# A change to a kernel

A Trainium2 kernel in Tile. Each change is traced through the code before it is run; then its result is given, and at the end why.

## The inputs

From the reference program:

~~~python
D_MODEL = 1024
BATCH = 1
SEQ = 256
DEPTH = 2
GRID_W = 64
CTX_LEN = 256
HEAD_DIM = 64
N_MIXERS = 4
GROUP_W = D_MODEL // N_MIXERS
MIX_W = N_MIXERS * GROUP_W
A_HEADS = GROUP_W // HEAD_DIM
A_KV_HEADS = A_HEADS // 2
WINDOW = 128
WIN_BLOCK = 128
B_HEADS = GROUP_W // HEAD_DIM
NB_ROWS = 8
NB_COLS = 16
NB_KEY_COLS = 2 * NB_COLS
CONV_W = 3
D_HEADS = GROUP_W // HEAD_DIM
SCAN_CHUNK = 64
LB_FLOOR = 1e-20
ROPE_THETA = 10000.0
AXIS_DIM = HEAD_DIM // 2
PEER_HEADS = 8
PEER_NKEYS = 128
PEER_EXPERTS = PEER_NKEYS * PEER_NKEYS
PEER_DQ = D_MODEL // 4
PEER_TOPK = 16
PEER_TOKEN_BLOCK = 128
N_MOD = 6
EPS = 1e-6
MASK_VALUE = -1e30
SPLIT_SIZES = (A_HEADS * HEAD_DIM, A_KV_HEADS * HEAD_DIM, A_KV_HEADS * HEAD_DIM,
               B_HEADS * HEAD_DIM, B_HEADS * HEAD_DIM, B_HEADS * HEAD_DIM,
               GROUP_W, GROUP_W, GROUP_W,
               GROUP_W, GROUP_W, GROUP_W, GROUP_W, GROUP_W)
IN_W = sum(SPLIT_SIZES)
_drawn_inputs = setup_inputs
def setup_inputs(seed: int = 0) -> dict:
    key = jax.random.key(seed)
    ks = jax.random.split(key, 21)
    nrm = lambda k, shape, s: jax.random.normal(k, shape, jnp.float32) * s
    return {
        'x': nrm(ks[0], (BATCH, SEQ, D_MODEL), 1.0),
        'c': nrm(ks[1], (BATCH, D_MODEL), 1.0),
        'ctx': nrm(ks[2], (BATCH, CTX_LEN, D_MODEL), 1.0),
        'c_ctx': nrm(ks[3], (D_MODEL,), 1.0),
        'w_mod': nrm(ks[4], (DEPTH, D_MODEL, N_MOD * D_MODEL), 0.5 * D_MODEL ** -0.5),
        'b_mod': nrm(ks[5], (DEPTH, N_MOD * D_MODEL), 0.02),
        'norm_mix': 1.0 + nrm(ks[6], (DEPTH, D_MODEL), 0.02),
        'norm_ffn': 1.0 + nrm(ks[7], (DEPTH, D_MODEL), 0.02),
        'w_in': nrm(ks[8], (DEPTH, D_MODEL, IN_W), D_MODEL ** -0.5),
        'conv_w': nrm(ks[9], (DEPTH, CONV_W, GROUP_W), CONV_W ** -0.5),
        'attn_sink': nrm(ks[10], (DEPTH, A_HEADS), 0.5),
        'na_rpb': nrm(ks[11], (DEPTH, B_HEADS, 2 * NB_ROWS - 1, 2 * NB_COLS - 1), 0.1),
        'lb_logits': nrm(ks[12], (DEPTH, GROUP_W), 0.5),
        'group_norm': 1.0 + nrm(ks[13], (DEPTH, MIX_W), 0.02),
        'w_out': nrm(ks[14], (DEPTH, MIX_W, D_MODEL), MIX_W ** -0.5),
        'peer_wq': nrm(ks[15], (DEPTH, D_MODEL, PEER_HEADS * PEER_DQ), D_MODEL ** -0.5),
        'peer_k1': nrm(ks[16], (DEPTH, PEER_NKEYS, PEER_DQ // 2), (PEER_DQ // 2) ** -0.5),
        'peer_k2': nrm(ks[17], (DEPTH, PEER_NKEYS, PEER_DQ // 2), (PEER_DQ // 2) ** -0.5),
        'peer_u': nrm(ks[18], (DEPTH, PEER_EXPERTS, D_MODEL), D_MODEL ** -0.5),
        'peer_v': nrm(ks[19], (DEPTH, PEER_EXPERTS, D_MODEL), PEER_HEADS ** -0.5),
        'final_norm': 1.0 + nrm(ks[20], (D_MODEL,), 0.02),
    }
def setup_inputs(seed=0):
    import zlib
    import numpy as np
    out = dict(_drawn_inputs(seed))
    spreads = {}
    factors = {'norm_mix': 4.002,
     'norm_ffn': 4.656,
     'attn_sink': 8.0,
     'na_rpb': 8.0,
     'group_norm': 4.936,
     'final_norm': 2.962}
    for name, (base, spread) in spreads.items():
        noise = np.random.default_rng([zlib.crc32(name.encode()), seed]).standard_normal(out[name].shape)
        drawn = base * np.exp(spread * noise) if base else spread * noise
        out[name] = jnp.asarray(drawn.astype(out[name].dtype))
    for name, factor in factors.items():
        out[name] = (out[name] * factor).astype(out[name].dtype)
    return out
~~~

## The kernel

This version passes the check below. Parts that the changes do not touch are left out, as marked.

~~~python
import math
from contextlib import ExitStack
import numpy as np
import concourse.bass as bass
import concourse.tile as tile
from concourse import mybir
F32 = mybir.dt.float32
F32R = mybir.dt.float32r
BF16 = mybir.dt.bfloat16
I32 = mybir.dt.int32
U32 = mybir.dt.uint32
U8 = mybir.dt.uint8
# ... lines 13 to 15 left out
PSUM = bass.MemoryType.PSUM
DRAM = bass.MemoryType.DRAM
P = 128
D = 1024
KT = 8
C = 256
T = 512
DEPTH = 2
# ... lines 24 to 26 left out
NE = 128
# ... lines 28 to 44 left out
def _constants():
# ... lines 46 to 75 left out
    out["iota"] = np.tile(np.arange(P, dtype=np.float32), (P, 1))
# ... lines 77 to 82 left out
    dcol = np.clip(kc[None, :] - qc[:, None], -15, 15) + 15
    r = np.arange(4)
    drow = r[None, :] - r[:, None] + 7
    return drow, dcol, ok
def _layout(inp):
    a = {}
    f = lambda v: np.ascontiguousarray(v)
    xT = np.concatenate([inp["ctx"][0], inp["x"][0]], 0).T
# ... lines 91 to 97 stand in the diff
    a["final_norm"] = f(inp["final_norm"].reshape(KT, P).T)
    w = inp["w_in"][:, :, _columns()]
    a["w_in"] = f(w.reshape(DEPTH, KT, P, 2 * len(SLABS), P).transpose(0, 3, 2, 1, 4))
    a["w_out"] = f(inp["w_out"].reshape(DEPTH, KT, P, KT, P).transpose(0, 3, 2, 1, 4))
    a["w_q"] = f(inp["peer_wq"].reshape(DEPTH, KT, P, 16, P).transpose(0, 3, 2, 1, 4))
    a["k12"] = f(np.stack([inp["peer_k1"], inp["peer_k2"]], 1).transpose(0, 3, 1, 2))
    a["uT"] = f(inp["peer_u"].reshape(DEPTH, NE, P, KT, P).transpose(0, 1, 4, 3, 2))
    a["v"] = f(inp["peer_v"].reshape(DEPTH, NE, P, D))
    a["conv_w"] = f(inp["conv_w"].reshape(DEPTH, 3, 2, P).transpose(0, 3, 2, 1))
    a["sink"] = f(inp["attn_sink"])
    a["lb"] = f(inp["lb_logits"].reshape(DEPTH, 2, P).transpose(2, 1, 0))
    drow, dcol, ok = _rpb_index()
    g = inp["na_rpb"][:, :, drow[:, None, :, None], dcol[None, :, None, :]]
    g = np.where(ok[None, None, None, :, None, :], g, np.float32(NEG))
    a["bias"] = f(g.reshape(DEPTH, 4, 2, P, C).transpose(0, 2, 3, 1, 4))
    a.update(_constants())
    return a
class Kernel:
    def __init__(self, tc, A, out, dbg=None):
        self.tc, self.nc, self.A, self.out = tc, tc.nc, A, out
# ... lines 118 to 122 left out
    def t(self, pool, shape, dt=F32, tag=None, bufs=None):
        kw = {} if bufs is None else {"bufs": bufs}
        return pool.tile(shape, dt, tag=tag, name=self.nm(tag), **kw)
    def split(self, pool, src, shape, tag, bufs, low="gpsimd", high="scalar"):
        nc = self.nc
        h = self.t(pool, shape, F32R, tag + "H", bufs)
        lo = self.t(pool, shape, F32R, tag + "L", bufs)
        if high == "scalar":
            nc.scalar.activation(h, src, AF.Copy)
        else:
            nc.vector.tensor_copy(h, src)
        e = nc.gpsimd if low == "gpsimd" else nc.vector
        e.tensor_tensor(lo, src, h.bitcast(F32), op=ALU.subtract)
        return h, lo
# ... lines 137 to 147 stand in the diff
        nc.sync.dma_start(self.ident, A["ident"])
        self.ones = self.t(pool, [P, P], tag="ones")
        nc.sync.dma_start(self.ones, A["ones"])
        self.cos = self.t(pool, [P, C], tag="cos")
        self.sin = self.t(pool, [P, C], tag="sin")
        self.amask = self.t(pool, [P, 2, T], tag="amask")
        self.lmask = self.t(pool, [P, len(LEVELS) + 1, P], U8, tag="lmask")
        self.cmask = self.t(pool, [P, T], tag="cmask")
        self.iota = self.t(pool, [P, P], tag="iota")
        self.iota128 = self.t(pool, [P, P], tag="iota128")
# ... lines 158 to 161 left out
    def consts_late(self, pool):
        nc, A = self.nc, self.A
        m = self.t(pool, [P, len(LEVELS) + 1, P], I32, tag="lm32", bufs=1)
        nc.sync.dma_start(m, A["lmask"])
        nc.vector.tensor_copy(self.lmask, m)
        for n in ("cmask", "cos", "sin", "amask", "iota"):
            nc.sync.dma_start(getattr(self, n), A[n])
        nc.vector.tensor_scalar(self.iota128, self.iota, 128.0, None, op0=ALU.mult)
    def silu_c(self, pool):
        nc = self.nc
        c = self.t(pool, [P, KT, 2], tag="cvec")
        nc.sync.dma_start(c, self.A["cT"])
        a = self.t(pool, [P, KT, 2], tag="cv1")
        l1 = self.t(pool, [P, KT, 2], tag="cv2")
        self.sc = self.t(pool, [P, KT, 2], tag="silu_c")
        self.sigmoid(a, l1, c)
        nc.vector.tensor_tensor(self.sc, c, a, op=ALU.mult)
    def sigmoid(self, out, tmp, z, tmp2=None):
        nc = self.nc
        nc.scalar.activation(tmp, z, AF.Abs)
        nc.scalar.activation(tmp, tmp, AF.Exp, scale=-1.0)
# ... lines 183 to 201 stand in the diff
    def rstd_from(self, out, ps, n, eng=None):
        nc = self.nc
        nc.scalar.activation(out, ps, AF.Ln, scale=1.0 / n, bias=self.eps)
        nc.scalar.activation(out, out, AF.Exp, scale=-0.5)
    def norm_mod(self, lo, modt, msc, msh, hp, wp, psp, tag):
        nc = self.nc
        n = T - lo
        ps = self.t(psp, [P, T], tag="mm")
        for k in range(KT):
            sq = self.t(wp, [P, T], tag="t2", bufs=5)
            nc.scalar.activation(sq[:, lo:], self.xT[:, k, lo:], AF.Square)
            nc.tensor.matmul(ps[:, lo:], self.ones, sq[:, lo:], start=k == 0, stop=k == KT - 1)
        rstd = self.t(wp, [P, T], tag="t2", bufs=5)
        self.rstd_from(rstd[:, lo:], ps[:, lo:], D)
        H = self.t(hp, [P, KT, T], F32R, tag=tag + "H", bufs=1)
        L = self.t(hp, [P, KT, T], F32R, tag=tag + "L", bufs=1)
        for k in range(KT):
            z = self.t(wp, [P, T], tag="t2", bufs=5)
            for s in range(lo // C, 2):
                c = slice(s * C, s * C + C)
                nc.vector.scalar_tensor_tensor(z[:, c], self.xT[:, k, c], modt[:, msc, k, s:s + 1], rstd[:, c],
                                               op0=ALU.mult, op1=ALU.mult)
                nc.scalar.activation(H[:, k, c], z[:, c], AF.Identity, bias=modt[:, msh, k, s:s + 1])
                nc.vector.scalar_tensor_tensor(L[:, k, c], z[:, c], modt[:, msh, k, s:s + 1],
                                               H[:, k, c].bitcast(F32), op0=ALU.add, op1=ALU.subtract)
# ... lines 227 to 233 stand in the diff
        ps = self.t(psp, [P, T], tag="mm")
        self.mm3(ps[:, lo:], [(w[0][:, k, :], w[1][:, k, :]) for k in range(KT)],
                 [(hx[0][:, k, lo:], hx[1][:, k, lo:]) for k in range(KT)])
        return ps
    def hgrn_lb(self, pool):
        nc = self.nc
        V = nc.vector
        lg = self.t(pool, [P, 2, 2], tag="lbl")
        nc.sync.dma_start(lg, self.A["lb"])
        mx = self.t(pool, [P, 2], tag="lbm")
        V.tensor_tensor(mx, lg[:, :, 0], lg[:, :, 1], op=ALU.max)
        V.tensor_tensor(lg, lg, mx.unsqueeze(2).to_broadcast([P, 2, 2]), op=ALU.subtract)
        e = self.t(pool, [P, 2, 2], tag="lbe")
        nc.scalar.activation(e, lg, AF.Exp)
        s = self.t(pool, [P, 2], tag="lbs")
        V.tensor_tensor(s, e[:, :, 0], e[:, :, 1], op=ALU.add)
        ls = self.t(pool, [P, 2], tag="lbls")
        nc.scalar.activation(ls, s, AF.Ln)
        V.tensor_tensor(lg, lg, ls.unsqueeze(2).to_broadcast([P, 2, 2]), op=ALU.subtract)
        nc.scalar.activation(e, lg, AF.Exp)
        c = self.t(pool, [P, 2], tag="lbc")
        V.tensor_copy(c, lg[:, :, 0])
        a = self.t(pool, [P, 2], tag="lba")
        V.tensor_scalar(a, lg[:, :, 1], LOG_FLOOR, None, op0=ALU.max)
        amc = self.t(pool, [P, 2], tag="lbamc")
        V.tensor_tensor(amc, a, c, op=ALU.subtract)
        namc = self.t(pool, [P, 2], tag="lbnamc")
        V.tensor_scalar(namc, amc, -1.0, None, op0=ALU.mult)
        sc = self.t(pool, [P, 2], tag="lbsc")
        V.tensor_copy(sc, e[:, :, 0])
        of = self.t(pool, [P, 2], tag="lbof")
        V.tensor_scalar(of, e[:, :, 1], 1e-20, 0.0, op0=ALU.subtract, op1=ALU.min)
        self.lb1 = (c, amc, namc, sc, of)
        z = self.t(pool, [P, 1], tag="lb0")
        V.memset(z, -LOG_FLOOR)
        self.lb0 = z
    def gates(self, l, z, ct, k_out, G_out, rev, pool):
        nc = self.nc
        V, S = nc.vector, nc.scalar
# ... lines 273 to 275 left out
        S.activation(a, a, AF.Exp, scale=-1.0)
        S.activation(a, a, AF.Ln, bias=self.one)
        V.scalar_tensor_tensor(ls, z, 0.0, a, op0=ALU.min, op1=ALU.subtract)
        u = self.t(pool, [P, T], tag="t2", bufs=5)
        V.tensor_tensor(u, ls, z, op=ALU.subtract)
# ... lines 281 to 284 left out
        else:
            c, amc, namc, sc, of = [x[:, ct:ct + 1] for x in self.lb1]
            V.tensor_scalar(k_out, u, sc, of, op0=ALU.mult, op1=ALU.add)
        S.activation(a, ls, AF.Abs, bias=namc)
        S.activation(a, a, AF.Exp, scale=-1.0)
        S.activation(a, a, AF.Ln, bias=self.one)
        V.scalar_tensor_tensor(a, ls, amc, a, op0=ALU.max, op1=ALU.add)
# ... lines 292 to 297 left out
    def hgrn(self, l, q, k, G, di, pool, psp, opool):
        nc = self.nc
        V, S, Gp = nc.vector, nc.scalar, nc.gpsimd
        lo = 0 if l == 0 else C
# ... lines 302 to 305 left out
        for d in range(2):
# ... lines 307 to 316 left out
            order = (0, 1, 2) if d == 0 else (1, 0, 3)
            prev = None
            nxt = {0: 1, 1: 2, 2: 3} if d == 0 else {1: 0, 0: 3, 3: 2}
            for n in order:
                pt = self.t(psp, [P, T], tag="tr")
# ... lines 322 to 329 left out
                st = self.t(opool, [P, 2, 64], tag="st", bufs=6)
# ... lines 331 to 344 left out
        for n, s in enumerate(LEVELS + (0,)):
# ... lines 346 to 350 left out
            else:
                nb = ntok // (2 * s)
# ... lines 353 to 370 left out
            for t0 in range(lo // P, 4, 2):
                for hh in range(2):
                    pg = self.t(psp, [P, 2, 2, P], tag="sc")
# ... lines 374 to 398 left out
    def attention(self, name, l, qT, kx, kc, v, heads, tt, y, pool, psp, mask=None, sink=None):
        nc = self.nc
        V, S = nc.vector, nc.scalar
        isctx = tt < 2
        n = C if isctx else T
        rm = self.t(pool, [P, 4], tag="rm", bufs=2)
        rs = self.t(pool, [P, 4], tag="rs", bufs=2)
        Pt = [self.t(pool, [P, 2, T], tag="big", bufs=6) for _ in range(2)]
        Pm = [Pt[h // 2][:, h % 2, :] for h in range(4)]
        src = []
        for h, (qi, ki, half, vc) in enumerate(heads):
            r = slice(half * 64, half * 64 + 64)
            ps = self.t(psp, [P, T], tag="sc")
            qa = qT[r, qi, tt * P:tt * P + P]
            if isctx:
                nc.tensor.matmul(ps[:, :C], qa, kc(ki)[r], start=True, stop=True)
                S.activation(Pm[h][:, :C], ps[:, :C], AF.Copy)
                V.tensor_reduce(rm[:, h:h + 1], ps[:, :C], axis=AX.X, op=ALU.max)
            else:
                nc.tensor.matmul(ps, qa, kx(ki)[r], start=True, stop=True)
                V.tensor_tensor_reduce(Pm[h], ps, mask(h), 1.0, -3.0e38, op0=ALU.add, op1=ALU.max,
                                       accum_out=rm[:, h:h + 1])
        if sink is not None:
            V.tensor_tensor(rm, rm, sink, op=ALU.max)
        nm = self.t(pool, [P, 4], tag="nm", bufs=2)
        V.tensor_scalar(nm, rm, -1.0, None, op0=ALU.mult)
        for h in range(4):
            S.activation(Pm[h][:, :n], Pm[h][:, :n], AF.Exp, bias=nm[:, h:h + 1], accum_out=rs[:, h:h + 1])
        if sink is not None:
            es = self.t(pool, [P, 4], tag="es", bufs=2)
            V.tensor_tensor(es, sink, rm, op=ALU.subtract)
            S.activation(es, es, AF.Exp)
            V.tensor_tensor(rs, rs, es, op=ALU.add)
        rz = self.t(pool, [P, 4], tag="rz", bufs=2)
        V.reciprocal(rz, rs)
        nk = n // P
        for h, (qi, ki, half, vc) in enumerate(heads):
            pt = self.t(psp, [P, 4, P], tag="tr")
            for c in range(nk):
                nc.tensor.transpose(pt[:, c, :], Pm[h][:, c * P:(c + 1) * P], self.ident)
            PT = self.t(pool, [P, 4, P], tag="PT", bufs=2)
            S.activation(PT[:, :nk], pt[:, :nk], AF.Copy)
            po = self.t(psp, [P, 64], tag="o")
            for c in range(nk):
                nc.tensor.matmul(po, PT[:, c, :], v[:, c, vc:vc + 64], start=c == 0, stop=c == nk - 1)
            V.tensor_scalar(y[:, tt, h * 64:h * 64 + 64], po, rz[:, h:h + 1], None, op0=ALU.mult)
    def group_out(self, l, g, y, tts, yT, pool, psp):
        nc = self.nc
        V, S = nc.vector, nc.scalar
        lo = tts[0]
        ss = self.t(pool, [P, 4], tag="ss", bufs=2)
        for tt in tts:
            j = self.t(pool, [P, 256], tag="junk", bufs=1)
            S.activation(j, y[:, tt, :], AF.Square, accum_out=ss[:, tt:tt + 1])
        rstd = self.t(pool, [P, 4], tag="rg", bufs=2)
        self.rstd_from(rstd[:, lo:], ss[:, lo:], 256)
        for tt in tts:
            V.tensor_scalar(y[:, tt, :], y[:, tt, :], rstd[:, tt:tt + 1], None, op0=ALU.mult)
        for ct in range(2):
            pt = self.t(psp, [P, T], tag="tr")
            for tt in tts:
                nc.tensor.transpose(pt[:, tt * P:(tt + 1) * P], y[:, tt, ct * P:(ct + 1) * P], self.ident)
            k = g * 2 + ct
            c = slice(lo * P, T)
            gn = self.gn[l][:, k:k + 1]
# ... lines 464 to 470 stand in the diff
        lo = C if last else 0
        tts = list(range(lo // P, 4))
        with ExitStack() as es:
            hp = es.enter_context(tc.tile_pool(name=f"hp{l}", bufs=1))
            wp = es.enter_context(tc.tile_pool(name=f"wp{l}", bufs=2))
            fp = es.enter_context(tc.tile_pool(name=f"fp{l}", bufs=1))
            psp = es.enter_context(tc.tile_pool(name=f"ps{l}", bufs=2, space=PSUM))
            hx = self.norm_mod(0, modt, 1, 0, hp, fp, psp, "h")
            self.dbg(f"hH{l}", hx[0].bitcast(F32))
            self.dbg(f"hL{l}", hx[1].bitcast(F32))
            def feat(name, ct, lo):
                w = self.w_slab(wp, A["w_in"][l, SLABS.index(name) * 2 + ct])
                return self.proj(w, hx, lo, psp)
            def rows(name, dst, scale=1.0, lo=0):
                for ct in range(2):
                    ps = feat(name, ct, lo)
                    S.activation(dst[:, ct, lo:], ps[:, lo:], AF.Copy, scale=scale)
            def tokens(ps, lo, out):
                x = self.t(fp, [P, T], tag="t2", bufs=5)
                S.activation(x[:, lo:], ps[:, lo:], AF.Copy)
                pt = self.t(psp, [P, 4, P], tag="tr")
                for tt in range(lo // P, 4):
                    nc.tensor.transpose(pt[:, tt, :], x[:, tt * P:(tt + 1) * P], self.ident)
                if out is not None:
                    V.tensor_copy(out, pt)
                return pt
            q = self.t(fp, [P, 2, T], tag="dq")
            rows("dq", q, lo=lo)
            kd, Gd = [], []
            for d in range(2):
                kk = self.t(fp, [P, 2, T], tag=f"dk{d}")
                gg = self.t(fp, [P, 2, T], tag=f"dG{d}")
                for ct in range(2):
                    self.gates(l, feat(("zf", "zb")[d], ct, 0), ct, kk[:, ct, :], gg[:, ct, :], d == 1, fp)
                kd.append(kk)
                Gd.append(gg)
            di = self.t(fp, [P, 4, 256], tag="di")
            for ct in range(2):
                tokens(feat("di", ct, 0), 0, di[:, :, ct * P:(ct + 1) * P])
# ... lines 510 to 515 stand in the diff
            S.activation(ak[:, 0, :], feat("akv", 0, 0), AF.Copy)
            av = self.t(fp, [P, 4, P], tag="av")
            tokens(feat("akv", 1, 0), 0, av)
            swap = [i ^ 16 for i in range(32)]
            for x in (aq[:, 0, C:], aq[:, 1, C:], ak[:, 0, C:]):
                sh = self.t(fp, [P, T], tag="t2", bufs=5)[:, :C]
                V.stream_shuffle(sh, x, mask=swap)
# ... lines 523 to 528 stand in the diff
            for ct in range(2):
                ps = feat("cc", ct, lo)
                V.tensor_tensor(u[:, ct, lo:], u[:, ct, lo:], ps[:, lo:], op=ALU.mult)
                w = self.cw[l]
                V.tensor_scalar(yc[:, ct, lo:], u[:, ct, lo:], w[:, ct, 1:2], None, op0=ALU.mult)
                us = u[:, ct, lo:].rearrange("p (s t) -> p s t", t=C)
                ys = yc[:, ct, lo:].rearrange("p (s t) -> p s t", t=C)
                V.scalar_tensor_tensor(ys[:, :, 1:], us[:, :, :C - 1], w[:, ct, 0:1], ys[:, :, 1:],
                                       op0=ALU.mult, op1=ALU.add)
                V.scalar_tensor_tensor(ys[:, :, :C - 1], us[:, :, 1:], w[:, ct, 2:3], ys[:, :, :C - 1],
                                       op0=ALU.mult, op1=ALU.add)
# ... lines 540 to 552 stand in the diff
                sg = yd[:, lo // P:, ct * P:(ct + 1) * P]
# ... lines 554 to 568 stand in the diff
                    for hh in range(2):
                        b = self.t(fp, [P, 2, T], tag="big", bufs=6)
                        Gp.memset(b[:, :, :C], 0.0)
                        nc.sync.dma_start(b[:, :, C:], A["bias"][l, tt - 2, :, hh * 2:hh * 2 + 2])
# ... lines 573 to 582 stand in the diff
            self.dbg(f"yd{l}", yd)
            self.group_out(l, 0, ya, tts, yT, fp, psp)
            self.group_out(l, 1, yb, tts, yT, fp, psp)
            ps = self.t(psp, [P, T], tag="mm")
            for ct in range(2):
                sq = self.t(fp, [P, T], tag="t2", bufs=5)
                S.activation(sq[:, lo:], yc[:, ct, lo:], AF.Square)
                nc.tensor.matmul(ps[:, lo:], self.ones, sq[:, lo:], start=ct == 0, stop=ct == 1)
            rstd = self.t(fp, [P, T], tag="t2", bufs=5)
            self.rstd_from(rstd[:, lo:], ps[:, lo:], 256)
            for ct in range(2):
                k = 4 + ct
                gn = self.gn[l][:, k:k + 1]
                V.tensor_tensor(yc[:, ct, lo:], yc[:, ct, lo:], rstd[:, lo:], op=ALU.mult)
                S.activation(yT[0][:, k, lo:], yc[:, ct, lo:], AF.Copy, scale=gn)
                V.scalar_tensor_tensor(yT[1][:, k, lo:], yc[:, ct, lo:], gn, yT[0][:, k, lo:].bitcast(F32),
                                       op0=ALU.mult, op1=ALU.subtract)
            self.group_out(l, 3, yd, tts, yT, fp, psp)
            self.dbg(f"yTH{l}", yT[0].bitcast(F32))
            self.dbg(f"yTL{l}", yT[1].bitcast(F32))
# ... lines 603 to 609 left out
        V = self.nc.vector
# ... lines 611 to 618 left out
    def select(self, tt, v16, i16f, pool, psp):
        nc = self.nc
        V, S, Gp = nc.vector, nc.scalar, nc.gpsimd
# ... lines 622 to 626 left out
        for a0, a1, nb in REGIONS:
# ... lines 628 to 653 left out
        V.tensor_scalar(ei, ei, 127, None, op0=ALU.bitwise_and)
        jf = self.t(pool, [P, NHEAD, TOPK], tag="jf", bufs=2)
        V.tensor_copy(jf, ei)
        V.tensor_tensor(eid, eid, jf, op=ALU.subtract)
# ... lines 658 to 661 left out
        V.tensor_reduce(sm, ts, axis=AX.X, op=ALU.add)
        V.reciprocal(sm, sm)
        V.tensor_tensor(ts, ts, sm.unsqueeze(2).to_broadcast([P, NHEAD, TOPK]), op=ALU.mult)
        pt = self.t(psp, [P, 4, P], tag="G")
        for n, x in enumerate((jf, eid, ts)):
            nc.tensor.transpose(pt[:, n, :], x.rearrange("p h k -> p (h k)"), self.ident)
        sl = self.t(pool, [P, 3, P], tag="slots", bufs=2)
        S.activation(sl, pt[:, :3], AF.Copy)
        return sl
    def peer(self, l, modt, side=None):
        nc, A, tc = self.nc, self.A, self.tc
        V, S, Gp = nc.vector, nc.scalar, nc.gpsimd
        last = l == DEPTH - 1
        lo = C if last else 0
        n = T - lo
        tts = list(range(lo // P, 4))
        nsp = NSP1 if last else NSP0
        with ExitStack() as es:
# ... lines 680 to 686 stand in the diff
                ga = self.t(cp, [P, 2, T], tag="ga", bufs=3)
                for e in range(2):
                    w = self.t(cp, [P, KT, P], tag="uraw", bufs=3)
                    nc.sync.dma_start(w, A["uT"][l, i + e])
                    wh, wl = self.split(cp, w, [P, KT, P], "u", 2)
                    ps = self.t(psp, [P, T], tag="S")
                    self.mm3(ps[:, lo:], [(wh[:, k, :], wl[:, k, :]) for k in range(KT)],
                             [(h2[0][:, k, lo:], h2[1][:, k, lo:]) for k in range(KT)])
                    S.activation(ga[:, e, lo:], ps[:, lo:], AF.Gelu_apprx_tanh)
                return ga
            with ExitStack() as e1:
                sp = e1.enter_context(tc.tile_pool(name=f"psm{l}", bufs=1))
                v16 = self.t(sp, [P, 4, 16, 16], tag="v16")
                i16 = self.t(sp, [P, 4, 16, 16], U32, tag="i16")
                i16f = self.t(sp, [P, 4, 16, 16], tag="i16f")
                with tc.tile_pool(name=f"pq{l}", bufs=2) as qp:
                    h2 = self.norm_mod(lo, modt, 4, 3, cp, qp, _Alias(psp, mm="S"), "p")
                    self.dbg(f"h2H{l}", h2[0].bitcast(F32))
                    k12 = self.t(qp, [P, 2, P], tag="k12", bufs=1)
                    nc.sync.dma_start(k12, A["k12"][l])
                    for hq in range(NHEAD):
                        for half in range(2):
                            ws = self.w_slab(qp, A["w_q"][l, hq * 2 + half])
                            ps = self.proj(ws, h2, lo, _Alias(psp, mm="S"))
                            qT = self.t(qp, [P, T], tag="qT", bufs=2)
                            S.activation(qT[:, lo:], ps[:, lo:], AF.Copy)
                            pq = self.t(psp, [P, 4, P], tag="G")
                            for tt in tts:
                                nc.tensor.matmul(pq[:, tt, :], qT[:, tt * P:(tt + 1) * P], k12[:, half, :],
                                                 start=True, stop=True)
                            sc = self.t(qp, [P, 4, P], tag="sck", bufs=2)
                            S.activation(sc[:, tts[0]:], pq[:, tts[0]:], AF.Copy)
                            for tt in tts:
                                self.topk_rows(sc, tt, hq * 2 + half, v16, i16, sp)
                    V.tensor_copy(i16f[:, tts[0]:], i16[:, tts[0]:])
                    iv = i16f[:, tts[0]:].rearrange("p t (h x) k -> p (t h) x k", x=2)[:, :, 0, :]
                    V.tensor_scalar(iv, iv, 128.0, None, op0=ALU.mult)
                with tc.tile_pool(name=f"pg{l}", bufs=1) as gp:
# ... lines 725 to 744 stand in the diff
            with ExitStack() as e2:
                vp = e2.enter_context(tc.tile_pool(name=f"pv{l}", bufs=2))
                acc = self.t(cp if last else vp, [P, KT, T], tag="acc", bufs=1) if not last else None
# ... lines 748 to 766 stand in the diff
                    for d in range(KT):
                        dc = slice(d * P, d * P + P)
                        lhs = [(vh[:, e, dc], vl[:, e, dc]) for e in range(2)]
                        rhs = [(ah[:, e, lo:], al[:, e, lo:]) for e in range(2)]
                        if last:
                            self.mm3(pacc[d // 2][:, d % 2, :], lhs, rhs, start=g == 0 and d % 2 == 0,
                                     stop=g == len(order) - 1, skip=True)
                        else:
                            ps = self.t(psp, [P, T], tag="V", bufs=4)
                            self.mm3(ps, lhs, rhs)
                            if g == 0:
                                V.tensor_copy(acc[:, d, :], ps)
                            else:
                                V.tensor_tensor(acc[:, d, :], acc[:, d, :], ps, op=ALU.add)
                    if side:
                        side(g, vp, psp)
                for d in range(KT):
                    for s in range(lo // C, 2):
                        c = slice(s * C, s * C + C)
# ... lines 786 to 788 left out
    def run(self, stop=None):
        nc, A, tc = self.nc, self.A, self.tc
        V, S = nc.vector, nc.scalar
        with ExitStack() as es:
            cp = es.enter_context(tc.tile_pool(name="cp", bufs=1))
            S.preload_act_table_set("natural_log_exp_and_others")
            self.consts(cp)
            self.xT = self.t(cp, [P, KT, T], tag="xT")
            self.silu_c(cp)
            self.bmod, self.nmix, self.nffn, self.gn, self.cw, self.sink = [], [], [], [], [], []
            for l in range(DEPTH):
                for lst, name, shape in ((self.bmod, "b_mod", [P, 6, KT]), (self.nmix, "norm_mix", [P, KT]),
                                         (self.nffn, "norm_ffn", [P, KT]), (self.gn, "group_norm", [P, KT]),
                                         (self.cw, "conv_w", [P, 2, 3])):
                    t = self.t(cp, shape, tag=f"{name}{l}")
                    nc.gpsimd.dma_start(t, A[name][l])
                    lst.append(t)
                t = self.t(cp, [P, 4], tag=f"sink{l}")
                nc.gpsimd.dma_start(t, A["sink"][l:l + 1, :].to_broadcast([P, 4]))
                self.sink.append(t)
# ... lines 809 to 843 stand in the diff
            if stop == "peer0":
                return
            self.mixers(1, mods[1])
            self.dbg("xT1_1", self.xT)
            self.peer(1, mods[1])
            self.dbg("xT2_1", self.xT)
            with tc.tile_pool(name="fn", bufs=2) as fp, tc.tile_pool(name="fnp", bufs=1, space=PSUM) as fpp:
                ps = self.t(fpp, [P, C], tag="fps")
                for k in range(KT):
                    sq = self.t(fp, [P, C], tag="sq")
                    S.activation(sq, self.xT[:, k, C:], AF.Square)
                    nc.tensor.matmul(ps, self.ones, sq, start=k == 0, stop=k == KT - 1)
                rstd = self.t(fp, [P, C], tag="rstd", bufs=1)
                self.rstd_from(rstd, ps, D)
                o = self.t(fp, [P, KT, C], tag="o", bufs=1)
                for k in range(KT):
                    V.scalar_tensor_tensor(o[:, k, :], self.xT[:, k, C:], fin[:, k:k + 1], rstd,
                                           op0=ALU.mult, op1=ALU.mult)
# ... lines 862 to 867 left out
def kernel(**inputs):
    import concourse.bacc as _bacc
    from concourse.bass_utils import run_bass_kernel_spmd as _run
    inp = {k: np.asarray(v) for k, v in inputs.items()}
    arrays = _layout(inp)
    nc = _bacc.Bacc("TRN2", target_bir_lowering=False, num_devices=1)
    A = {}
    feeds = {}
    for name, a in arrays.items():
        feeds[f"in_{name}_dram"] = a
        A[name] = nc.dram_tensor(f"in_{name}_dram", a.shape, mybir.dt.from_np(a.dtype), kind="ExternalInput").ap()
# ... lines 879 to 884 left out
~~~

## The check

Each version is built for the chip and then run in the instruction-level simulator with its race detector on. The run must end, and the outputs must be finite and agree with the reference within bounds. A version can fail by a data race, a semaphore race, a deadlock, NaN or inf, wrong values, a read of memory that it has not written, or a refusal by the build. The simulator fills memory that was never written with NaN and refuses most reads of bytes that still belong to an earlier tile. Tile gives a tile its slot at its first write; tiles of one tag take their slots in the order in which the code first writes them, while other ready work may be reordered; a deadlock over slots is found when the kernel is built.

## Change 1, to the kernel above

~~~diff
--- before.py
+++ after.py
@@ -91,7 +91,8 @@
     a["xT"] = f(xT.reshape(KT, P, T).transpose(1, 0, 2))
     cT = np.stack([inp["c_ctx"], inp["c"][0]], -1)
     a["cT"] = f(cT.reshape(KT, P, 2).transpose(1, 0, 2))
-    a["w_mod"] = f(inp["w_mod"])
+    a["w_sh1"] = f(inp["w_mod"][0, :, :D].reshape(KT, P, D).transpose(1, 0, 2))
+    a["w_modT"] = f(inp["w_mod"].reshape(DEPTH, D, 6, KT, P).transpose(0, 2, 3, 4, 1))
     a["b_mod"] = f(inp["b_mod"].reshape(DEPTH, 6, KT, P).transpose(0, 3, 1, 2))
     for n in ("norm_mix", "norm_ffn", "group_norm"):
         a[n] = f(inp[n].reshape(DEPTH, KT, P).transpose(0, 2, 1))
@@ -137,11 +138,9 @@
     def mm3(self, ps, lhs, rhs, start=True, stop=True, skip=False):
         nc = self.nc
         n = len(lhs)
-        for k in range(n):
-            (ah, al), (bh, bl) = lhs[k], rhs[k]
-            for m, (x, y) in enumerate(((ah, bh), (ah, bl), (al, bh))):
-                nc.tensor.matmul(ps, x, y, start=start and k == 0 and m == 0,
-                                 stop=stop and k == n - 1 and m == 2, skip_group_check=skip)
+        seq = [(lhs[k][m], rhs[k][0]) for k in range(n) for m in range(2)] + [(lhs[k][0], rhs[k][1]) for k in range(n)]
+        for m, (x, y) in enumerate(seq):
+            nc.tensor.matmul(ps, x, y, start=start and m == 0, stop=stop and m == len(seq) - 1, skip_group_check=skip)
     def consts(self, pool):
         nc, A = self.nc, self.A
         self.ident = self.t(pool, [P, P], tag="ident")
@@ -183,19 +182,40 @@
         nc.scalar.activation(tmp, tmp, AF.Ln, bias=self.one)
         nc.vector.scalar_tensor_tensor(out, z, 0.0, tmp, op0=ALU.min, op1=ALU.subtract)
         nc.scalar.activation(out, out, AF.Exp)
-    def mod_part(self, l, m, modt, wpool, pspool):
-        nc, A = self.nc, self.A
-        ps = self.t(pspool, [P, KT, 2], tag="mm")
-        for half in range(2):
-            w = self.t(wpool, [P, KT, 512], tag="wmod")
-            nc.sync.dma_start(w, A["w_mod"][l, :, m * D + half * 512:m * D + half * 512 + 512]
-                              .rearrange("(k p) n -> p k n", p=P))
-            for q in range(4):
-                d = half * 4 + q
-                for k in range(KT):
-                    nc.tensor.matmul(ps[:, d, :], w[:, k, q * P:(q + 1) * P], self.sc[:, k, :],
-                                     start=k == 0, stop=k == KT - 1)
-        nc.vector.tensor_tensor(modt[:, m], ps, self.bmod[l][:, m].unsqueeze(2).to_broadcast([P, KT, 2]), op=ALU.add)
+    def silu_rows(self, pool, pspool, tag):
+        nc = self.nc
+        rows = self.t(pool, [P, 2, D], tag="silu_rows", bufs=1)
+        for v in range(2):
+            for h in range(2):
+                ps = self.t(pspool, [P, 4, P], tag=tag)
+                for k in range(4):
+                    nc.tensor.matmul(ps[:, k, :], self.sc[:, h * 4 + k, v:v + 1].to_broadcast([P, P]), self.ident,
+                                     start=True, stop=True)
+                nc.scalar.activation(rows[:, v, h * 512:h * 512 + 512], ps.rearrange("p k n -> p (k n)"), AF.Copy)
+        return rows
+    def mod_rows(self, l, m, d, modt, rows, pool, tag, bufs, streams=(0, 1)):
+        nc = self.nc
+        w = self.t(pool, [P, D], tag=tag, bufs=bufs)
+        nc.sync.dma_start(w, self.A["w_modT"][l, m, d])
+        for v in streams:
+            j = self.t(pool, [P, D], BF16, tag="modj", bufs=1)
+            nc.vector.tensor_tensor_reduce(j, w, rows[:, v, :], 1.0, self.bmod[l][:, m, d:d + 1],
+                                           op0=ALU.mult, op1=ALU.add, accum_out=modt[:, m, d, v:v + 1])
+    def mod_first(self, modt, pool, pspool):
+        nc = self.nc
+        w = self.t(pool, [P, KT, D], tag="wsh1")
+        r = self.t(pool, [2, D], tag="sh1row")
+        pt = self.t(pspool, [P, KT, 2], tag="mt")
+        for h in range(2):
+            c = slice(h * 512, h * 512 + 512)
+            nc.sync.dma_start(w[:, :, c], self.A["w_sh1"][:, :, c])
+            ps = self.t(pspool, [2, 512], tag="mm")
+            for k in range(KT):
+                nc.tensor.matmul(ps, self.sc[:, k, :], w[:, k, c], start=k == 0, stop=k == KT - 1)
+            nc.scalar.activation(r[:, c], ps, AF.Copy)
+            for d in range(h * 4, h * 4 + 4):
+                nc.tensor.transpose(pt[:, d, :], r[:, d * P:(d + 1) * P], self.ident[:2, :2])
+        nc.vector.tensor_tensor(modt[:, 0], pt, self.bmod[0][:, 0].unsqueeze(2).to_broadcast([P, KT, 2]), op=ALU.add)
     def fold_norm(self, modt, m, norm):
         self.nc.vector.scalar_tensor_tensor(modt[:, m], modt[:, m], 1.0,
                                             norm.unsqueeze(2).to_broadcast([P, KT, 2]), op0=ALU.add, op1=ALU.mult)
@@ -227,7 +247,7 @@
         return H, L
     def w_slab(self, pool, src):
         nc = self.nc
-        w = self.t(pool, [P, KT, P], tag="wraw", bufs=2)
+        w = self.t(pool, [P, KT, P], tag="wraw", bufs=3)
         nc.sync.dma_start(w, src)
         return self.split(pool, w, [P, KT, P], "w", 2)
     def proj(self, w, hx, lo, psp):
@@ -464,7 +484,7 @@
             S.activation(yT[0][:, k, c], pt[:, c], AF.Copy, scale=gn)
             V.scalar_tensor_tensor(yT[1][:, k, c], pt[:, c], gn, yT[0][:, k, c].bitcast(F32),
                                    op0=ALU.mult, op1=ALU.subtract)
-    def mixers(self, l, modt):
+    def mixers(self, l, modt, rest=None):
         nc, A, tc = self.nc, self.A, self.tc
         V, S, Gp = nc.vector, nc.scalar, nc.gpsimd
         last = l == DEPTH - 1
@@ -510,6 +530,7 @@
             self.dbg(f"dk0{l}", kd[0])
             self.dbg(f"dG0{l}", Gd[0])
             self.dbg(f"dG1{l}", Gd[1])
+            of = self.hgrn(l, q, kd, Gd, di, fp, psp, fp)
             aq = self.t(fp, [P, 2, T], tag="aq")
             rows("aq", aq, 0.125, lo)
             ak = self.t(fp, [P, 1, T], tag="ak")
@@ -523,6 +544,11 @@
                 Gp.tensor_tensor(sh, sh, self.sin, op=ALU.mult)
                 V.tensor_tensor(x, x, self.cos, op=ALU.mult)
                 V.tensor_tensor(x, x, sh, op=ALU.add)
+            ya = self.t(fp, [P, 4, 256], tag="ya")
+            ahead = [(0, 0, 0, 0), (1, 0, 0, 0), (0, 0, 1, 64), (1, 0, 1, 64)]
+            for tt in tts:
+                self.attention("a", l, aq, lambda ki: ak[:, ki, :], lambda ki: ak[:, ki, :C], av, ahead, tt, ya, fp, psp,
+                               mask=lambda h: self.amask[:, tt - 2, :], sink=self.sink[l])
             u = self.t(fp, [P, 2, T], tag="big", bufs=6)
             yc = self.t(fp, [P, 2, T], tag="yc")
             rows("cx", u, lo=lo)
@@ -540,13 +566,6 @@
             for ct in range(2):
                 ps = feat("cb", ct, lo)
                 V.tensor_tensor(yc[:, ct, lo:], yc[:, ct, lo:], ps[:, lo:], op=ALU.mult)
-            bq = self.t(fp, [P, 2, T], tag="bq")
-            rows("bq", bq, 0.125, lo)
-            bk = self.t(fp, [P, 2, T], tag="bk")
-            rows("bk", bk)
-            bv = self.t(fp, [P, 4, 256], tag="bv")
-            for ct in range(2):
-                tokens(feat("bv", ct, 0), 0, bv[:, :, ct * P:(ct + 1) * P])
             yd = self.t(fp, [P, 4, 256], tag="yd")
             for ct in range(2):
                 pt = tokens(feat("dg", ct, lo), lo, None)[:, lo // P:, :]
@@ -554,15 +573,21 @@
                 tmp = self.t(fp, [P, T], tag="t2", bufs=5)[:, :T - lo].rearrange("p (t c) -> p t c", c=P)
                 self.sigmoid(sg, tmp, pt)
                 V.tensor_tensor(sg, sg, pt, op=ALU.mult)
-            yT = (self.t(hp, [P, KT, T], F32R, tag="hH"), self.t(hp, [P, KT, T], F32R, tag="hL"))
-            ya = self.t(fp, [P, 4, 256], tag="ya")
+            for tt in tts:
+                yv = yd[:, tt, :].rearrange("p (c h d) -> p h c d", c=2, h=2)
+                for hh in range(2):
+                    V.tensor_tensor(yv[:, hh], of(tt, hh), yv[:, hh], op=ALU.mult)
+            if rest:
+                rest(wp)
+            bq = self.t(fp, [P, 2, T], tag="dk0")
+            rows("bq", bq, 0.125, lo)
+            bk = self.t(fp, [P, 2, T], tag="dk1")
+            rows("bk", bk)
+            bv = self.t(fp, [P, 4, 256], tag="dG0")
+            for ct in range(2):
+                tokens(feat("bv", ct, 0), 0, bv[:, :, ct * P:(ct + 1) * P])
             yb = self.t(fp, [P, 4, 256], tag="yb")
-            of = self.hgrn(l, q, kd, Gd, di, fp, psp, fp)
-            ahead = [(0, 0, 0, 0), (1, 0, 0, 0), (0, 0, 1, 64), (1, 0, 1, 64)]
             bhead = [(0, 0, 0, 0), (0, 0, 1, 64), (1, 1, 0, 128), (1, 1, 1, 192)]
-            for tt in tts:
-                self.attention("a", l, aq, lambda ki: ak[:, ki, :], lambda ki: ak[:, ki, :C], av, ahead, tt, ya, fp, psp,
-                               mask=lambda h: self.amask[:, tt - 2, :], sink=self.sink[l])
             for tt in tts:
                 bias = []
                 if tt >= 2:
@@ -573,10 +598,7 @@
                         bias.append(b)
                 self.attention("b", l, bq, lambda ki: bk[:, ki, :], lambda ki: bk[:, ki, :C], bv, bhead, tt, yb, fp, psp,
                                mask=lambda h: bias[h // 2][:, h % 2, :])
-            for tt in tts:
-                yv = yd[:, tt, :].rearrange("p (c h d) -> p h c d", c=2, h=2)
-                for hh in range(2):
-                    V.tensor_tensor(yv[:, hh], of(tt, hh), yv[:, hh], op=ALU.mult)
+            yT = (self.t(hp, [P, KT, T], F32R, tag="hH"), self.t(hp, [P, KT, T], F32R, tag="hL"))
             self.dbg(f"ya{l}", ya)
             self.dbg(f"yb{l}", yb)
             self.dbg(f"yc{l}", yc)
@@ -680,7 +702,7 @@
             cp = es.enter_context(tc.tile_pool(name=f"pc{l}", bufs=1))
             dp = es.enter_context(tc.tile_pool(name=f"pd{l}", bufs=1, space=DRAM))
             psp = es.enter_context(tc.tile_pool(name=f"pp{l}", bufs=2, space=PSUM))
-            Gd = self.t(dp, [NE, P, T], tag="gd")
+            Gd = self.t(dp, [P, 8, NE, 64], tag="gd")
             sp_d = self.t(dp, [NE, P, T], tag="spd")
             loads = {}
             def u_pair(i):
@@ -725,20 +747,20 @@
                     for tt in tts:
                         sl = self.select(tt, v16, i16f, sp, psp)
                         self.dbg(f"slots{l}_{tt}", sl)
-                        st = self.t(gp, [P, NE, P], tag="gst")
-                        for t0 in range(0, P, 4):
-                            pg = self.t(psp, [P, 4, P], tag="G")
-                            for t in range(t0, t0 + 4):
-                                Y = self.t(sp, [P, P], tag="Y", bufs=4)
-                                V.tensor_scalar(Y, self.iota, sl[:, 0, t:t + 1], sl[:, 2, t:t + 1],
-                                                op0=ALU.is_equal, op1=ALU.mult)
-                                X = self.t(sp, [P, P], tag="X", bufs=4)
-                                V.tensor_scalar(X, self.iota128, sl[:, 1, t:t + 1], None, op0=ALU.is_equal)
-                                nc.tensor.matmul(pg[:, t - t0, :], Y, X, start=True, stop=True)
-                            S.activation(st[:, :, t0:t0 + 4], pg.rearrange("p t i -> p i t"), AF.Copy)
-                        for q in range(4):
-                            r = slice(q * 32, q * 32 + 32)
-                            nc.sync.dma_start(Gd[r, :, tt * P:(tt + 1) * P].rearrange("i j t -> j i t"), st[:, r, :])
+                        for b in range(2):
+                            st = self.t(gp, [P, NE, 64], tag="gst", bufs=2)
+                            for t0 in range(0, 64, 4):
+                                pg = self.t(psp, [P, 4, P], tag="G")
+                                for t in range(4):
+                                    x = b * 64 + t0 + t
+                                    Y = self.t(sp, [P, P], tag="Y", bufs=4)
+                                    V.tensor_scalar(Y, self.iota, sl[:, 0, x:x + 1], sl[:, 2, x:x + 1],
+                                                    op0=ALU.is_equal, op1=ALU.mult)
+                                    X = self.t(sp, [P, P], tag="X", bufs=4)
+                                    V.tensor_scalar(X, self.iota128, sl[:, 1, x:x + 1], None, op0=ALU.is_equal)
+                                    nc.tensor.matmul(pg[:, t, :], Y, X, start=True, stop=True)
+                                S.activation(st[:, :, t0:t0 + 4], pg.rearrange("p t i -> p i t"), AF.Copy)
+                            nc.sync.dma_start(Gd[:, tt * 2 + b], st)
                     for i in range(0, nsp, 2):
                         ga = u_pair(i)
                         nc.sync.dma_start(sp_d[i:i + 2, :, lo:].rearrange("i j t -> j i t"), ga[:, :, lo:])
@@ -748,19 +770,27 @@
                 if last:
                     pacc = [self.t(psp, [P, 2, C], tag=f"pa{b}", bufs=1) for b in range(4)]
                 order = list(range(nsp, NE, 2)) + list(range(0, nsp, 2))
+                def fetch(i):
+                    if i >= nsp:
+                        return u_pair(i)
+                    ga = self.t(cp, [P, 2, T], tag="ga", bufs=3)
+                    nc.sync.dma_start(ga[:, :, lo:], sp_d[i:i + 2, :, lo:].rearrange("i j t -> j i t"))
+                    return ga
+                nxt = fetch(order[0])
                 for g, i in enumerate(order):
-                    if i >= nsp:
-                        ga = u_pair(i)
-                    else:
-                        ga = self.t(cp, [P, 2, T], tag="ga", bufs=3)
-                        nc.sync.dma_start(ga[:, :, lo:], sp_d[i:i + 2, :, lo:].rearrange("i j t -> j i t"))
-                    gt = self.t(vp, [P, 2, T], tag="gt")
-                    nc.sync.dma_start(gt[:, :, lo:], Gd[i:i + 2, :, lo:].rearrange("i j t -> j i t"))
-                    V.tensor_tensor(gt[:, :, lo:], gt[:, :, lo:], ga[:, :, lo:], op=ALU.mult)
+                    ga = nxt
+                    if g + 1 < len(order):
+                        nxt = fetch(order[g + 1])
+                    nb = n // 64
+                    gt = self.t(vp, [P, 8, 2, 64], tag="gt")
+                    nc.sync.dma_start(gt[:, :nb], Gd[:, lo // 64:, i:i + 2, :])
+                    V.tensor_tensor(ga[:, :, lo:].rearrange("p e (b t) -> p e b t", t=64),
+                                    ga[:, :, lo:].rearrange("p e (b t) -> p e b t", t=64),
+                                    gt[:, :nb].rearrange("p b e t -> p e b t"), op=ALU.mult)
                     ah = self.t(vp, [P, 2, T], F32R, tag="ah")
                     al = self.t(vp, [P, 2, T], F32R, tag="al")
-                    S.activation(ah[:, :, lo:], gt[:, :, lo:], AF.Copy)
-                    V.tensor_tensor(al[:, :, lo:], gt[:, :, lo:], ah[:, :, lo:].bitcast(F32), op=ALU.subtract)
+                    S.activation(ah[:, :, lo:], ga[:, :, lo:], AF.Copy)
+                    V.tensor_tensor(al[:, :, lo:], ga[:, :, lo:], ah[:, :, lo:].bitcast(F32), op=ALU.subtract)
                     w = self.t(vp, [P, 2, D], tag="vraw")
                     nc.sync.dma_start(w, A["v"][l, i:i + 2].rearrange("i j d -> j i d"))
                     vh, vl = self.split(vp, w, [P, 2, D], "v", 2, low="vector")
@@ -809,35 +839,36 @@
             fin = self.t(cp, [P, KT], tag="fin")
             nc.gpsimd.dma_start(fin, A["final_norm"])
             mods = [self.t(cp, [P, 6, KT, 2], tag=f"mod{l}") for l in range(DEPTH)]
-            with tc.tile_pool(name="wm", bufs=3) as wm, tc.tile_pool(name="wmp", bufs=2, space=PSUM) as wmp:
-                for m in (0, 1):
-                    self.mod_part(0, m, mods[0], wm, wmp)
-                    if m == 0:
-                        nc.sync.dma_start(self.xT, A["xT"])
-                self.fold_norm(mods[0], 1, self.nmix[0])
-                self.consts_late(wm)
-                for m in (2, 3, 4, 5):
-                    self.mod_part(0, m, mods[0], wm, wmp)
-                self.fold_norm(mods[0], 4, self.nffn[0])
-            self.hgrn_lb(cp)
+            with tc.tile_pool(name="sr", bufs=1) as srp:
+                with tc.tile_pool(name="wm", bufs=1) as wm, tc.tile_pool(name="wmp", bufs=2, space=PSUM) as wmp:
+                    nc.sync.dma_start(self.xT, A["xT"])
+                    rows = self.silu_rows(srp, wmp, "mm")
+                    self.mod_first(mods[0], wm, wmp)
+                    for d in range(KT):
+                        self.mod_rows(0, 1, d, mods[0], rows, wm, "wmod", 4)
+                    self.fold_norm(mods[0], 1, self.nmix[0])
+                    self.consts_late(wm)
+                self.hgrn_lb(cp)
+                def rest(pool):
+                    for m in (2, 3, 4, 5):
+                        for d in range(KT):
+                            self.mod_rows(0, m, d, mods[0], rows, pool, "wraw", 3)
+                    self.fold_norm(mods[0], 4, self.nffn[0])
+                self.mixers(0, mods[0], rest)
             self.dbg("mod0", mods[0])
-            self.mixers(0, mods[0])
             self.dbg("xT1_0", self.xT)
             if stop == "mix0":
                 return
+            todo = [(m, d) for m in range(6) for d in range(KT)]
             def side(g, vp, psp):
-                if g >= 48:
-                    return
-                m, d = g // KT, g % KT
-                w = self.t(vp, [P, KT, P], tag="wmod1")
-                nc.sync.dma_start(w, A["w_mod"][1, :, g * P:(g + 1) * P].rearrange("(k p) n -> p k n", p=P))
-                ps = self.t(psp, [P, 2], tag="G")
-                for k in range(KT):
-                    nc.tensor.matmul(ps, w[:, k, :], self.sc[:, k, :], start=k == 0, stop=k == KT - 1)
-                V.tensor_tensor(mods[1][:, m, d], ps, self.bmod[1][:, m, d:d + 1].to_broadcast([P, 2]), op=ALU.add)
-                if g == 47:
-                    self.fold_norm(mods[1], 1, self.nmix[1])
-                    self.fold_norm(mods[1], 4, self.nffn[1])
+                if g == 0:
+                    self.rows1 = self.silu_rows(vp, psp, "G")
+                elif todo:
+                    m, d = todo.pop(0)
+                    self.mod_rows(1, m, d, mods[1], self.rows1, vp, "wmod1", 2, (0, 1) if m < 2 else (1,))
+                    if not todo:
+                        self.fold_norm(mods[1], 1, self.nmix[1])
+                        self.fold_norm(mods[1], 4, self.nffn[1])
             self.peer(0, mods[0], side)
             self.dbg("mod1", mods[1])
             self.dbg("xT2_0", self.xT)
~~~

### Trace

1. Hunks in order.
 - `_layout`: `w_mod` is replaced by `w_sh1` [P,8,1024] and `w_modT` [2,6,8,128,1024].
 - `mm3`: the order of the products changes.
 - `mod_part` gives way to `silu_rows`, `mod_rows` and `mod_first` (PSUM tags "mm", "mt", "G"; SBUF tags "silu_rows", "modj", "wsh1", "sh1row").
 - `wraw` goes from 2 to 3 bufs.
 - `mixers`: hgrn and attention "a" move up, `of` is consumed earlier, `rest(wp)` is added, bq/bk/bv take tags dk0/dk1/dG0, and yT is created later.
 - `peer`: `Gd` becomes [P,8,NE,64], `gst` becomes two 64-token tiles, `ga` is prefetched, and the product goes into `ga`.
 - `run`: pool "sr" is added, there is a new `side`, and layer 1 modulation uses a `streams` argument.

2. `mm3`. For each k, `lhs[k][m]` with m=0,1 meets `rhs[k][0]`, giving ah·bh and al·bh. The tail gives ah·bl. These are the same three products. `start` falls only on m=0 and `stop` on the last. In the last layer two d share a bank and only even d starts. The odd half finds cleared bits and overwrites, as the Trainium skill's page on PSUM states for disjoint columns. This is sound.

3. `silu_rows`. The stationary operand is `sc[q]` broadcast over 128 columns and the moving operand is the identity, so out[p,n] = sc[n, h*4+k, v]. The row index is h*512+k*128+n, which equals the input index of `cT` (KT,P). `ps` is [P,4,P] fp32 = 2048 bytes, one bank. Each of the four writes is a complete group, so clearing bits harms nothing.

4. `mod_rows`. `w_modT[l,m,d]` is [128 outputs, 1024 inputs]. The sum over the free axis of w·rows, with `bmod` as the initial value, lands in `modt[:, m, d, v:v+1]`. The accumulator tile is fp32; only the discarded `j` is bf16. The call has the argument places of the attention call, with a [P,1] operand where -3.0e38 stood. The Trainium skill does not say more about that form.

5. `mod_first`. Two halves run, each with 8 matmuls into [2,512] (one bank). The `r` halves are written before transposes d=0..3 and then 4..7. The identity is [2,2] for a 2-partition input. `pt` receives all eight d before `modt[:, 0]` reads it. The "mm" and "mt" tags with 2 bufs take 4 banks.

6. Does the mixers' reordering lose a tile? bq writes tag dk0 after hgrn and after the `of` multiply. kd and Gd have no printed reader after that. What `of` points to is left out, so no guess is made there. yT's tags hH/hL are first written in `group_out`, after every `feat` has read hx, bq/bk/bv included. `rest` writes m=2..5 with both streams, so layer 0's `fold_norm(mods[0], 4, ...)` reads complete bytes. wraw tiles are 4096 bytes in both uses.

7. Mixers space, layer 0. Rows add 8 KiB, wraw 4 and modj 2, while bq/bk/bv remove 12. The growth is 2 KiB; the total includes unseen hgrn tiles.

8. Gd. Write: `Gd[:, tt*2 + b]` from st [P,128,64]. Read: `Gd[:, lo // 64:, i:i + 2, :]`. Layer 0 has lo=0, nb=8, and all eight blocks are written by tt=0..3. Layer 1 has lo=256, nb=4, and blocks 4..7 are written by tt=2,3. `x = b*64+t0+t` reaches 127 at the end. The operands of the product are [P,2,nb,64] on both sides, three free dimensions, and agree in order (e,b,t).

9. Prefetch. At g=0 the tile for order[0] exists and order[1] is fetched. At any g two `ga` tiles live, and 3 slots exist. At g=63 nothing is fetched. No slot cycle appears. PSUM in layer 0: S 2, G 2, V 4 = 8 banks.

10. Space in layer 0's second peer stage, in bytes.
 - Pool pc: h2 32768, ga 12288, uraw 12288, uH+uL 16384 = 73728.
 - Pool pv: acc 16384, gt/ah/al 24576, vraw/vH/vL 49152, wmod1 8192, rows 8192, modj 2048 = 108544.
 - Pool cp: xT 16384, the printed constants about 10 to 11 KiB, and small tiles about 2 KiB, near 29700.
 - The sum is about 212000 against about 208 KiB. It fits narrowly; a few small tiles in left-out lines could shift it, so no refusal is claimed.

11. `side`. `todo` has 48 entries. g=0 makes the rows, and g=1..48 pop one each. Calls run for g=0..63, so all are done. At g=1, m=0, d=0, streams (0,1). At g=16, m=1, d=7, both streams. At g=17, m=2, d=0, streams `(1,)`, so only `modt[:, 2, 0, 1:2]` is written. At g=48, m=5, d=7, stream 1 again.

12. Which bytes of `mods[1]` are then unwritten? The column v=0 for m=2,3,4,5 is. The old `side` wrote both columns through `ps` [P,2]. `mods` comes from `self.t(cp, [P, 6, KT, 2], ...)` with no memset, and its slot in cp is its own. The printed `run` has no other writer before the peer.

13. Who reads them? At g=48, `self.fold_norm(mods[1], 4, self.nffn[1])` runs. Its instruction takes `modt[:, m]` whole as input: [P,KT,2], both columns. Column 0 of m=4 is 8 elements per partition that nothing wrote. `fold_norm(mods[1], 1, ...)` is covered, since m=1 had both streams.

14. Could the value stay harmless? Layer 1's `norm_mod(lo, modt, 4, 3, ...)` has lo=256, so `range(lo // C, 2)` is s=1 only. The garbage column does not feed the printed arithmetic of the output. The read itself still happens in every run, and the check counts a read of memory the kernel has not written.

15. Weighing. The certain fault is the whole-tile `fold_norm` for m=4 of layer 1, met at g=48 on every schedule. It would be reported as a read of never-written bytes, or as NaN on the way if the report comes from the value. The narrow space sum and the scalar operand of the reduce rank below it as unproven. The forecast is a failure by a read of unwritten memory.

Verdict before the run: it reads memory that it has not written, or goes out of bounds (chance of passing: 12 in 100).

### Result

The version read memory that it had not written, or went out of bounds.

~~~text
RuntimeError: Attempt to read data for sbuf tensor mod1_31_113 (id: 36) accessed memory that's partially uninitialized
~~~

## Trying a fix

Steps 11 to 13 found it: `mod1_31_113` is `mods[1]`, "partially uninitialized" in column 0 of m=4, which `fold_norm(mods[1], 4, ...)` reads. The fold must take only written columns. Narrowing it keeps the `(1,)` streams, which computing both would give up.

~~~diff
--- before.py
+++ after.py
@@ -217,7 +217,7 @@
                 nc.tensor.transpose(pt[:, d, :], r[:, d * P:(d + 1) * P], self.ident[:2, :2])
         nc.vector.tensor_tensor(modt[:, 0], pt, self.bmod[0][:, 0].unsqueeze(2).to_broadcast([P, KT, 2]), op=ALU.add)
-    def fold_norm(self, modt, m, norm):
-        self.nc.vector.scalar_tensor_tensor(modt[:, m], modt[:, m], 1.0,
-                                            norm.unsqueeze(2).to_broadcast([P, KT, 2]), op0=ALU.add, op1=ALU.mult)
+    def fold_norm(self, modt, m, norm, s0=0):
+        self.nc.vector.scalar_tensor_tensor(modt[:, m, :, s0:], modt[:, m, :, s0:], 1.0,
+                                            norm.unsqueeze(2).to_broadcast([P, KT, 2 - s0]), op0=ALU.add, op1=ALU.mult)
     def rstd_from(self, out, ps, n, eng=None):
         nc = self.nc
@@ -869,5 +869,5 @@
                     if not todo:
                         self.fold_norm(mods[1], 1, self.nmix[1])
-                        self.fold_norm(mods[1], 4, self.nffn[1])
+                        self.fold_norm(mods[1], 4, self.nffn[1], 1)
             self.peer(0, mods[0], side)
             self.dbg("mod1", mods[1])
~~~

With `s0` equal to 1 the fold reads and writes [P, KT, 1], column 1 alone, filled for all eight d before `todo` is empty. The other three folds keep both columns. Printed peer code of layer 1 uses s=1 only. No tile or space is added. The remaining risk is a left-out reader of column 0, likely in the mixers' gate at m=2 or the peer's at m=5, and values never yet compared. Chance of passing: 87 in 100.

The patched version passed the check.

The run confirms the cause: with column 1 alone folded for m = 4, the read of unwritten bytes is gone and the outputs agree; the patched version was not run on a chip. The patch cures the fault and gives up nothing: the `(1,)` streams stay and no order is added. The left-out readers of column 0 that the forecast feared did not show. Widening the streams for m = 4 in `side` was another place to mend.

## Why change 1 failed

The deciding rule is the check's refusal of a VectorE instruction's read of bytes that nothing wrote, whether or not the result is used later. Before the change, the `V.tensor_tensor` into `mods[1][:, m, d]` took both columns of `ps` at every m, so a fold over the whole `modt[:, m]` was safe.

On a chip the fold is elementwise, so stale bytes would stay in column 0. The `norm_mod` call in layer 1's peer, which takes m = 4, has lo = 256 and takes s = 1 only. The objection is the checker's alone; a chip was not run.

The trace in hindsight. Steps 11 to 13 decided it, and they hold. The recounts agree: 48 entries popped at g = 1 to 48, 73728 and 108544 bytes in the second peer stage, 8 PSUM banks. The sum of about 212000 in step 10 took the outer pool partly from an estimate, with lines left out. The patched version changes no buffer, so its passing run settles that the space suffices, and likewise that the build and simulator accept the [P,1] initial value of step 4. Step 6 left open the unprinted body behind `of`; the patched version keeps that order and met no objection. Step 14's view that column 0 does not feed the output is borne out by that run.

To carry over. When a change stops filling part of a tile because later stages do not need it, list every instruction that still takes the whole tile as input, in-place updates included, and check that its slice has narrowed too, or that something else has written the rest.
